# A change to a kernel

A Trainium2 kernel in Tile for eight cores. Each change is traced through the code before it is run; then its result is given, and at the end why.

## The inputs

From the reference program:

~~~python
D_MODEL = 1024
BATCH = 1
SEQ = 256
DEPTH = 2
MEM_LEN = 256
EPS = 1e-6
MIX_WIDTH = D_MODEL
GROUP_WIDTH = MIX_WIDTH // 4
GLA_HEADS = 4
GLA_DV = GROUP_WIDTH // GLA_HEADS
GLA_DK = GLA_DV // 2
GLA_RANK = 16
GLA_TAU = 16.0
GLA_CHUNK = 64
POOL_WINDOWS = (2, 4, 8, 16)
POOL_GROUPS = len(POOL_WINDOWS)
POOL_CG = GROUP_WIDTH // POOL_GROUPS
DSA_HEADS = 4
DSA_DH = GROUP_WIDTH // DSA_HEADS
IDX_HEADS = 8
IDX_DIM = 32
DSA_TOPK_MAX = 256
DSA_QBLOCK = 128
SGU_GROUPS = 4
SGU_CHUNK = 128
SGU_CG = GROUP_WIDTH // SGU_GROUPS
REL_BUCKETS = 32
REL_MAX_DIST = 128
XA_HEADS = 4
XA_DH = 64
D_FF = 2816
N_EXPERTS = 8
TOP_K = 2
D_FF_EXPERT = 3584
IN_SPLITS = (
    GLA_HEADS * GLA_DK, GLA_HEADS * GLA_DK, GROUP_WIDTH, GROUP_WIDTH, GLA_RANK,
    GROUP_WIDTH,
    GROUP_WIDTH, GROUP_WIDTH, GROUP_WIDTH, IDX_HEADS * IDX_DIM, IDX_DIM, IDX_HEADS,
    2 * GROUP_WIDTH,
)
IN_WIDTH = sum(IN_SPLITS)
kernel_name = 'hybrid_parallel_group_block'
F32 = jnp.float32
~~~

The reference program's inputs, by name, type and shape, before any split over the cores:

~~~text
x: bfloat16 [1, 256, 1024]
mem: bfloat16 [1, 256, 1024]
rel_bias: bfloat16 [32, 4]
final_norm: bfloat16 [1024]
norm_mix: bfloat16 [2, 1024]
w_in: bfloat16 [2, 1024, 2616]
gla_wa2: bfloat16 [2, 16, 128]
gla_ba: bfloat16 [2, 128]
gla_norm: bfloat16 [2, 256]
pool_w: bfloat16 [2, 4, 64, 64]
pool_b: bfloat16 [2, 4, 64]
pool_scale: bfloat16 [2, 256]
sgu_ln_g: bfloat16 [2, 256]
sgu_ln_b: bfloat16 [2, 256]
sgu_w: bfloat16 [2, 4, 128, 128]
sgu_b: bfloat16 [2, 4, 128]
w_out: bfloat16 [2, 1024, 1024]
norm_xa: bfloat16 [2, 1024]
norm_mem: bfloat16 [2, 1024]
xa_wq: bfloat16 [2, 1024, 256]
xa_wkv: bfloat16 [2, 1024, 512]
xa_wo: bfloat16 [2, 256, 1024]
norm_ffn: bfloat16 [2, 1024]
ffn_w1: bfloat16 [1, 1024, 2816]
ffn_w3: bfloat16 [1, 1024, 2816]
ffn_w2: bfloat16 [1, 2816, 1024]
router: bfloat16 [1, 1024, 8]
moe_w1: bfloat16 [1, 8, 1024, 3584]
moe_w3: bfloat16 [1, 8, 1024, 3584]
moe_w2: bfloat16 [1, 8, 3584, 1024]
~~~

## The kernel

This version passes the check below. Parts that the changes do not touch are left out, as marked.

~~~python
import math
import numpy as np
import ml_dtypes
import concourse.bass as bass
from concourse import mybir
from concourse.kernels.custom_comms.mesh import (
    tile_mesh_allgather_device,
    tile_mesh_alltoall_device,
    tile_mesh_reducescatter_device,
)
G8 = [list(range(8))]
BF = mybir.dt.bfloat16
F16 = mybir.dt.float16
F32 = mybir.dt.float32
AF = mybir.ActivationFunctionType
OP = mybir.AluOpType
AX = mybir.AxisListType
EPS = 1e-6
NEG = -1e30
CAP = 128
ALL8 = ("core_a", "core_b", "hbm")
G4 = ("core_b", "hbm")
# ... lines 23 to 45 left out
def _rel_bucket_onehot():
    d = 255 - np.arange(512)
    n = np.maximum(d, 0)
    nf = np.maximum(n, 1).astype(np.float32)
    large = 16 + (np.log(nf / np.float32(16)) / np.float32(math.log(8.0)) * np.float32(16)).astype(np.int32)
    large = np.minimum(large, 31)
    b = np.where(n < 16, n, large)
    oh = np.zeros((33, 512), np.float32)
    vis = d >= 0
    oh[b[vis], np.arange(512)[vis]] = 8.0
    oh[32, ~vis] = -240000.0
    return oh
def _pool_band():
    out = np.zeros((8, 128, 2, 128), np.float32)
    for pid in range(8):
        hf, g = pid // 4, pid % 4
        win = (2, 4, 8, 16)[g]
        for i in range(128):
            t = hf * 128 + i
            cnt = min(t + 1, win)
            for s in range(max(0, t - win + 1), t + 1):
                out[pid, s % 128, int(s // 128 != hf), i] += 1.0 / cnt
            out[pid, i, 0, i] -= 1.0
    return out.reshape(8, 128, 256)
def kernel(tc, ins, outs):
    nc = tc.nc
    bfn = ml_dtypes.bfloat16
    ar = np.arange(128)
    ident = np.eye(128, dtype=np.float32)
    anti = np.fliplr(ident).copy()
    blk = ((ar[:, None] // 64 == ar[None, :] // 64) & (ar[:, None] <= ar[None, :])).astype(np.float32)
    triu = (ar[:, None] <= ar[None, :]).astype(np.float32)
# ... lines 78 to 83 left out
    iota1 = np.tile(np.arange(1, 257, dtype=np.float32), (128, 1))
# ... lines 85 to 94 left out
    bias_dram = nc.dram_tensor("bias_scratch", [512], BF)
    pools = []
    def mkpool(**kw):
        p = tc.tile_pool(**kw)
        pools.append(p)
        return p.__enter__()
    cp = mkpool(name="cp", bufs=1)
    wp = mkpool(name="wp", bufs=1)
    ap = mkpool(name="ap", bufs=1)
    pp = mkpool(name="pp", bufs=6, space=bass.MemoryType.PSUM)
    pq = mkpool(name="pq", bufs=2, space=bass.MemoryType.PSUM)
    side = [False]
    def ps(name="ps", dt=F32, cols=512, parts=128):
        return (pq if side[0] else pp).tile([128, 512 if dt == F32 else 1024], dt, name=name, tag="c" if side[0] else "b")
    pid_s = nc.sync.partition_id()
# ... lines 110 to 115 left out
    TABLE = (AF.Exp, AF.Ln, AF.Gelu_apprx_tanh, AF.Tanh, AF.Silu)
    def nosync(frm, to):
        tc.add_manual_dep(frm.ins, to.ins.name, mybir.DependencyInfo(mybir.DependencyClass.NoSync, mybir.DependencyReason.DATA), reason="order")
    def act_set(name):
        i = nc.scalar.preload_act_table_set(name)
        for o in seg["ops"]:
            nosync(i, o)
        seg["ops"] = []
        seg["load"] = i
    act_set("natural_log_exp_and_others")
    xt = ap.tile([32, 1024], BF, name="xt", tag="t2a")
    nc.sync.dma_start(out=xt[:], in_=ins["x"][0])
    cbt = cp.tile([128, 768], BF, name="cbt")
    nc.scalar.dma_start(out=cbt[:, 0:128], in_=c_bf[:, 0:128])
    grow0 = cp.tile([16, 128], BF, name="grow0")
    nc.sync.dma_start(out=grow0[:], in_=ins["norm_mix"].rearrange("l (k p) -> (l k) p", p=128))
    mt = ap.tile([32, 1024], BF, name="mt", tag="t2b")
    nc.scalar.dma_start(out=mt[:], in_=ins["mem"][0])
    grow = cp.tile([56, 128], BF, name="grow")
    for i, nm in enumerate(("norm_mem", "norm_xa", "norm_ffn")):
        nc.scalar.dma_start(out=grow[16 * i : 16 * i + 16, :], in_=ins[nm].rearrange("l (k p) -> (l k) p", p=128))
    nc.scalar.dma_start(out=grow[48:56, :], in_=ins["final_norm"].rearrange("(k p) -> k p", p=128))
    I_b, J_b, BLK, TRIU, STRI, ONE = (cbt[:, i * 128 : (i + 1) * 128] for i in range(6))
    epsc = cp.tile([128, 1], F32, name="epsc")
    nc.vector.memset(epsc[:], EPS)
    ONEc = cp.tile([128, 1], F32, name="onec")
    nc.vector.memset(ONEc[:], 1.0)
    ones_h = cp.tile([128, 128], F16, name="ones_h")
    nc.vector.memset(ones_h[:], 1.0)
    gT0 = cp.tile([128, 16], BF, name="gT0")
    gT = cp.tile([128, 56], BF, name="gT")
# ... lines 147 to 149 left out
    def bc(a, shape):
        return a.to_broadcast(shape)
    def pace(d, after):
        for i in after if isinstance(after, (list, tuple)) else (after,):
            if i is not None:
                tc.add_manual_dep(d.ins, i.ins.name, mybir.DependencyInfo(mybir.DependencyClass.Sync, mybir.DependencyReason.DATA), reason="pace")
    OFF = dict(aq=0, ak=128, av=256, ag=512, lr=768, bu=784, cq=1040, ck=1296, cv=1552, qi=1808, ki=2064, wi=2096, du=2104, dv=2360)
    WIN = 1256
    def load_win(l, first=None, rest=None):
        w = wp.tile([128, 8, WIN], BF, name=f"win{l}", tag="win")
        src = ins["w_in"][l]
        def ld(c0, start, n, after=None):
            v = src[:, start : start + n] if isinstance(start, int) else src[:, bass.ds(start, n)]
            i = nc.sync.dma_start(out=w[:, :, c0 : c0 + n], in_=v.rearrange("(k p) c -> p k c", p=128))
            if after is not None:
                pace(i, after)
        ld(512, OFF["qi"], 296, first)
        ld(808, OFF["dv"], 256, first)
        nc.vector.tensor_copy(w[:, :, 128:256].rearrange("p k (j c) -> p k j c", j=4), bc(w[:, :, 768:800].unsqueeze(2), [128, 8, 4, 32]))
        r = rest() if callable(rest) else rest
        ld(64, g_s * 64 + OFF["ck"], 64, first)
        ld(0, g_s * 32 + OFF["ak"], 32, first)
        ld(32, OFF["lr"], 32, first)
        ld(256, g_s * 32 + OFF["aq"], 64, first)
        ld(320, g_s * 64 + OFF["cq"], 64, first)
        ld(1064, g_s * 64 + OFF["av"], 64, r)
        ld(1128, g_s * 64 + OFF["cv"], 64, r)
        ld(1192, g_s * 64 + OFF["bu"], 64, r)
        ld(384, g_s * 64 + OFF["ag"], 64, r)
        ld(448, g_s * 64 + OFF["du"], 64, r)
        return w
    def load_wout(l, after=None):
        w = wp.tile([128, 4, 2, 1024], BF, name=f"wout{l}", tag="wout")
        src = ins["w_out"][l].rearrange("(m h g p) c -> h m p g c", m=2, h=2, g=4, p=64)
        for m in range(2):
            for h in range(2):
                pace(nc.sync.dma_start(out=w[64 * h : 64 * h + 64, :, m, :], in_=src[h, m]), after)
        return w
    def load_xw(l, after=None):
        w = wp.tile([128, 4096], BF, name=f"xw{l}", tag="xw")
        wq = w[:, 0:2048].rearrange("p (k c) -> p k c", k=8)
        wo = w[:, 2048:4096].rearrange("p (k c) -> p k c", k=2)
        pace(nc.sync.dma_start(out=wq, in_=ins["xa_wq"][l].rearrange("(k p) c -> p k c", p=128)), after)
        pace(nc.sync.dma_start(out=wo, in_=ins["xa_wo"][l].rearrange("(k p) c -> p k c", p=128)), after)
        return wq, wo
    hT = cp.tile([128, 8, 32], F32, name="hT")
    def act(out, in_, f, bias=None, scale=None, **kw):
        i = act_raw(out, in_, f, bias, scale, **kw)
        if f in TABLE:
            nosync(i, seg["load"])
            seg["ops"].append(i)
        return i
    def act_raw(out, in_, f, bias=None, scale=None, **kw):
        a = dict(kw)
        if bias is not None:
            a["bias"] = bias
        if scale is not None:
            a["scale"] = scale
        return nc.scalar.activation(out, in_, f, **a)
    def warm(src, n):
        o = side[0]
        side[0] = True
        p = ps("warm")
        side[0] = o
        v = src[:].rearrange("p k t -> p (k t)")
        for _ in range(n):
            nc.tensor.matmul(p[:, 0:256], ones_h[:], v, start=True, stop=True)
    done = {}
    def rms(src, gain, name, out_dt=F16):
        sq = ap.tile([128, 8, 32], F16, name="rms_sq", bufs=2)
        act(sq[:], src[:], AF.Square)
        p = ps("rms_ps")
        for k in range(8):
            nc.tensor.matmul(p[:, 0:32], ones_h[:], sq[:, k, :], start=k == 0, stop=k == 7)
        warm(sq, 4)
        hg = src
        if gain is not None:
            hg = ap.tile([128, 8, 32], F32, name="rms_hg", tag="rms_hg", bufs=2)
            nc.vector.tensor_tensor(out=hg[:], in0=src[:], in1=bc(gain.unsqueeze(2), [128, 8, 32]), op=OP.mult)
        ln = ap.tile([128, 32], F32, name="rms_ln", bufs=2)
        act(ln[:], p[:, 0:32], AF.Ln, bias=epsc[:], scale=1.0 / 1024)
        act(ln[:], ln[:], AF.Exp, scale=-0.5)
        o = ap.tile([128, 8, 32], out_dt, name=name, bufs=1)
        done["rms"] = nc.vector.tensor_tensor(out=o[:], in0=hg[:], in1=bc(ln[:].unsqueeze(1), [128, 8, 32]), op=OP.mult)
        return o
    def tin(src, dst):
        p = ps("tin", BF)
        for k in range(8):
            nc.tensor.transpose(p[:, 32 * k : 32 * k + 32], src[:, 128 * k : 128 * k + 128], I_b[0:32, 0:32])
        nc.vector.tensor_copy(dst[:].rearrange("p k t -> p (k t)"), p[:, 0:256])
    def gather_hn(hn, name):
        o = ap.tile([128, 8, 8, 32], F16, name="hn_all", tag="hn_all", bufs=1)
        tile_mesh_allgather_device(tc, o[:].rearrange("p r k t -> p r (k t)"), hn[:].rearrange("p k t -> p (k t)"), "R p f -> S p R f", replica_groups=G8)
        return o
# ... lines 244 to 249 left out
    hn_all = gather_hn(hn, "mix0")
    warm(hn, 8)
    side[0] = True
# ... lines 253 to 255 left out
    mT = ap.tile([128, 8, 32], F32, name="mT")
    tin(mt, mT)
    mn = rms(mT, None, "mn")
    mn_all = ap.tile([128, 8, 8, 32], F16, name="mn_all", tag="part")
    tile_mesh_allgather_device(tc, mn_all[:].rearrange("p r k t -> p r (k t)"), mn[:].rearrange("p k t -> p (k t)"), "R p f -> S p R f", replica_groups=G8)
    side[0] = False
    nc.sync.dma_start(out=cbt[:, 128:768], in_=c_bf[:, 128:768])
    SMASKt = cp.tile([128, 256], F32, name="SMASKt")
    nc.gpsimd.memset(SMASKt[:], 1.0)
    nc.gpsimd.memset(SMASKt[:].rearrange("p (c i) -> p c i", i=64)[:, :, 0:1], 0.0)
    SMASK = SMASKt[:]
    IOTAt = cp.tile([128, 256], F32, name="IOTAt")
    nc.gpsimd.iota(IOTAt[:], [[1, 256]], base=1, channel_multiplier=0, allow_small_or_imprecise_dtypes=True)
    IOTA1 = IOTAt[:]
    I_h = cp.tile([128, 128], F16, name="I_h")
    nc.gpsimd.tensor_copy(I_h[:], I_b)
    hft = cp.tile([128, 258], F32, name="hft")
    nc.sync.dma_start(out=hft[:], in_=c_hf[bass.ds(hf_s, 1), :, :].rearrange("o p c -> p (o c)"))
    CAUS, HF, NHF = hft[:, 0:256], hft[:, 256:257], hft[:, 257:258]
    band = cp.tile([128, 2, 128], BF, name="band")
    nc.sync.dma_start(out=band[:], in_=c_band[bass.ds(pid_s, 1), :, :].rearrange("o p (a t) -> p (o a) t", a=2))
    oh = cp.tile([33, 512], BF, name="oh")
    nc.sync.dma_start(out=oh[:], in_=c_oh[:, :])
    rb = cp.tile([33, 1], BF, name="rb")
    nc.vector.memset(rb[:], 1.0)
    nc.sync.dma_start(out=rb[0:32, :], in_=ins["rel_bias"][:, :])
    wa2 = cp.tile([128, 2, 32], BF, name="wa2")
    nc.sync.dma_start(out=wa2[32:48, :, :], in_=ins["gla_wa2"].rearrange("l r c -> r l c"))
    prm = cp.tile([128, 16], BF, name="prm")
# ... lines 285 to 290 left out
    prf = cp.tile([128, 16], F32, name="prf")
    nc.gpsimd.tensor_copy(prf[:], prm[:])
    plw = cp.tile([64, 2, 64], BF, name="plw")
    nc.sync.dma_start(out=plw[:], in_=ins["pool_w"].rearrange("l o c d -> c (l o) d"))
    lng = cp.tile([128, 2, 64], BF, name="lng")
    lnb = cp.tile([128, 2, 64], BF, name="lnb")
    nc.sync.dma_start(out=lng[:], in_=ins["sgu_ln_g"].rearrange("l c -> (l c)").partition_broadcast(128).rearrange("p (l c) -> p l c", l=2))
    nc.sync.dma_start(out=lnb[:], in_=ins["sgu_ln_b"].rearrange("l c -> (l c)").partition_broadcast(128).rearrange("p (l c) -> p l c", l=2))
    sgw = cp.tile([128, 2, 128], BF, name="sgw")
    nc.sync.dma_start(out=sgw[:], in_=ins["sgu_w"].rearrange("l o t s -> t (l o) s"))
    sgb = cp.tile([1, 2, 128], BF, name="sgb")
    nc.sync.dma_start(out=sgb[:], in_=ins["sgu_b"].rearrange("l o t -> o l t"))
    ZB = cp.tile([128, 128], BF, name="ZB")
    nc.gpsimd.memset(ZB[:], 0.0)
    kv_k = cp.tile([64, 2, 256], F16, name="kv_k")
    kv_v = cp.tile([128, 2, 2, 64], F16, name="kv_v")
    late = {}
    def late_loads():
        wkv = cp.tile([128, 2, 8, 64], BF, name="wkv")
        nc.sync.dma_start(out=wkv[:], in_=ins["xa_wkv"].rearrange("l (k p) c -> p l k c", p=128))
        late["wkv"] = wkv
        rtb = cp.tile([128, 8, 8], BF, name="rtb")
        nc.sync.dma_start(out=rtb[:], in_=ins["router"][0].rearrange("(k p) e -> p k e", p=128))
        rtf = cp.tile([128, 8, 8], F32, name="rtf")
        nc.gpsimd.tensor_copy(rtf[:], rtb[:])
        late["rtf"] = rtf
    def kv_compute():
        wkv = late["wkv"]
        side[0] = True
        wg = cp.tile([128, 2, 8, 64], F16, name="wkvg")
        mnc = ap.tile([128, 8, 256], F16, name="mnc", tag="hn_all")
        nc.gpsimd.tensor_copy(mnc[:].rearrange("p k (r t) -> p k r t", r=8), mn_all[:].rearrange("p r k t -> p k r t"))
        for l in range(2):
            nc.gpsimd.tensor_tensor(out=wg[:, l], in0=wkv[:, l], in1=bc(gains["norm_mem"][:, l, :].unsqueeze(2), [128, 8, 64]), op=OP.mult)
        for l in range(2):
            p = ps("kvk")
            for k in range(8):
                nc.tensor.matmul(p[0:64, 0:256], wg[:, l, k, :], mn_all[:, :, k, :], start=k == 0, stop=k == 7)
            nc.scalar.copy(kv_k[:, l, :], p[0:64, 0:256])
            p = ps("kvv")
            for a in range(2):
                for k in range(8):
                    nc.tensor.matmul(p[:, 64 * a : 64 * a + 64], mnc[:, k, 128 * a : 128 * a + 128], wg[:, l, k, :], start=k == 0, stop=k == 7)
            nc.scalar.copy(kv_v[:, l].rearrange("p a c -> p (a c)"), p[:, 0:128])
        kv12 = ap.tile([128, 6144], F16, name="kv12", tag="kv12")
        kA = kv12[0:64, 0:4096].rearrange("p (r f) -> p r f", r=8)
        vA = kv12[:, 4096:6144].rearrange("p (r f) -> p r f", r=8)
        tile_mesh_allgather_device(tc, kA, kv_k[:].rearrange("p l m -> p (l m)"), "R p f -> S p R f", replica_groups=G8)
        tile_mesh_allgather_device(tc, vA, kv_v[:].rearrange("p l a c -> p (l a c)"), "R p f -> S p R f", replica_groups=G8)
        side[0] = False
        return kA, vA
    Tb = cp.tile([128, 256], BF, name="Tb")
    def bias_prep(after):
        p = ps("bias")
        nc.tensor.matmul(p[0:1, 0:512], rb[0:33, :], oh[0:33, :], start=True, stop=True)
        bv = cp.tile([1, 512], BF, name="bv")
        nosync(nc.scalar.copy(bv[:], p[0:1, 0:512]), after)
        nc.sync.dma_start(out=bias_dram[:].unsqueeze(0), in_=bv[:])
        nc.sync.dma_start(out=Tb[:, 0:128], in_=bass.AP(bias_dram, 128, [[1, 128], [1, 128]]))
        nc.sync.dma_start(out=Tb[:, 128:256], in_=bass.AP(bias_dram, (1 - hf_s) * 256, [[1, 128], [1, 128]]))
    sgT = cp.tile([128, 2, 128], BF, name="sgT")
    def sgu_prep():
        for l in range(2):
            p = ps("sgt", BF)
            nc.tensor.transpose(p[:, 0:128], sgw[:, l, :], I_b)
            nosync(nc.vector.tensor_tensor(out=sgT[:, l, :], in0=p[:, 0:128], in1=TRIU, op=OP.mult), done["hno2"])
    m1 = ins["moe_w1"][0, 0].rearrange("(k p) f -> p k f", p=128)
    m3 = ins["moe_w3"][0, 0].rearrange("(k p) f -> p k f", p=128)
    m2 = ins["moe_w2"][0, 0].rearrange("(f p) c -> p f c", p=128)
    pieces = [(src, i) for i in range(14) for src in (m1, m3)]
    wtiles = []
    def prefetch(n, after=None):
        for _ in range(n):
            src, i = pieces[len(wtiles)]
            t = wp.tile([128, 8, 256], BF, name=f"mp{len(wtiles)}", tag=f"mp{len(wtiles)}")
            pace(nc.sync.dma_start(out=t[:], in_=src[:, :, 256 * i : 256 * i + 256]), after)
            wtiles.append(t[:])
    def prefetch_area(tag, n, after=None):
        big = wp.tile([128, n, 8, 256], BF, name="ma_" + tag, tag=tag)
        for j in range(n):
            src, i = pieces[len(wtiles)]
            pace(nc.sync.dma_start(out=big[:, j], in_=src[:, :, 256 * i : 256 * i + 256]), after)
            wtiles.append(big[:, j])
    def mixers(l, hn_all, win):
        hno = ap.tile([128, 2, 8, 128], F16, name="hno", tag="hno")
        first = nc.vector.tensor_copy(hno[:, 0].rearrange("p k (r t) -> p k r t", r=4), hn_all[:, bass.ds(hf_v * 4, 4), :, :].rearrange("p r k t -> p k r t"))
        done["hno2"] = nc.vector.tensor_copy(hno[:, 1].rearrange("p k (r t) -> p k r t", r=4), hn_all[:, bass.ds(4 - hf_v * 4, 4), :, :].rearrange("p r k t -> p k r t"))
        second = done["hno2"]
        hh = lambda k: hno[:, 0, k, :]
        def wst(c0, n, full):
            p = ps("z")
            for k in range(8):
                if full:
                    nc.tensor.matmul(p[0:n, 0:256], win[:, k, c0 : c0 + n], hno[:, :, k, :], start=k == 0, stop=k == 7)
                else:
                    nc.tensor.matmul(p[0:n, 0:128], win[:, k, c0 : c0 + n], hh(k), start=k == 0, stop=k == 7)
            return p
        qiT = ap.tile([128, 2, 128], F16, name="qiT")
        for j in range(2):
            p = wst(512 + 128 * j, 128, False)
            nc.vector.tensor_copy(qiT[:, j, :], p[:, 0:128])
        kiT = ap.tile([128, 256], F16, name="kiT")
        p = wst(128, 128, True)
        kic = nc.scalar.copy(kiT[:], p[:, 0:256])
        if l == 0:
            side[0] = True
            bias_prep(kic)
            side[0] = False
        pn2 = ps("n2")
        for k in range(8):
            nc.tensor.matmul(pn2[:, 0:264], hh(k), win[:, k, 800:1064], start=k == 0, stop=k == 7)
        wi = ap.tile([128, 8], F32, name="wi")
        nc.vector.tensor_copy(wi[:], pn2[:, 0:8])
        sc = ap.tile([128, 256], F32, name="sc")
        scw = ap.tile([128, 256], F32, name="scw")
        rl = ap.tile([128, 4, 512], F32, name="rl", tag="rl")
# ... lines 407 to 412 left out
        for h in range(8):
# ... lines 414 to 417 left out
            else:
                acc = sc if h % 2 == 0 else scw
                nc.vector.scalar_tensor_tensor(out=acc[:], in0=r, scalar=wi[:, h : h + 1], in1=CAUS if h == 0 else acc[:], op0=OP.mult, op1=OP.add)
        nc.vector.tensor_tensor(out=sc[:], in0=sc[:], in1=scw[:], op=OP.add)
        z1 = ap.tile([128, 256], F16, name="z1")
        p = wst(0, 128, True)
        nc.scalar.copy(z1[:], p[:, 0:256])
        z3 = ap.tile([128, 128], F16, name="z3")
        p = wst(256, 128, False)
        nc.scalar.copy(z3[:], p[:, 0:128])
        zt = ap.tile([128, 2, 192], F16, name="zt")
        for a in range(2):
            p = ps("n1")
            for k in range(8):
                nc.tensor.matmul(p[:, 0:192], hno[:, a, k, :], win[:, k, 1064:1256], start=k == 0, stop=k == 7)
            nc.scalar.copy(zt[:, a, :], p[:, 0:192])
        p4 = wst(384, 128, False)
        pl = ps("lg")
        nc.tensor.matmul(pl[0:32, 0:256], wa2[32:48, l, :], z1[32:48, :], start=True, stop=True)
        side[0] = True
        plg = ps("lgt")
        side[0] = False
        nc.tensor.matmul(plg[:, 0:256], J_b, Tb[:], start=True, stop=False)
        nc.tensor.matmul(plg[:, 0:256], z3[64:128, :], z1[64:128, :], start=False, stop=True)
        if l == 0:
            side[0] = True
            sgu_prep()
            side[0] = False
            late_loads()
            late["kA"], late["vA"] = kv_compute()
        gv = ap.tile([128, 256], F32, name="gv")
        act_set("gelu_apprx_tanh_and_others")
        act(gv[:], pn2[:, 8:264], AF.Gelu_apprx_tanh)
        gu = ap.tile([128, 128], F32, name="gu")
        act(gu[64:128, :], p4[64:128, 0:128], AF.Gelu_apprx_tanh)
        tg = ap.tile([64, 128], F32, name="tg")
        act(tg[:], p4[0:64, 0:128], AF.Tanh, scale=0.5)
        act_set("natural_log_exp_and_others")
        gs = ap.tile([64, 128], F32, name="gs")
        nc.vector.scalar_tensor_tensor(out=gs[:], in0=tg[:], scalar=1.0, in1=p4[0:64, 0:128], op0=OP.add, op1=OP.mult)
        nc.vector.tensor_scalar(out=gs[:], in0=gs[:], scalar1=prf[0:64, 2 + l : 3 + l], scalar2=0.5, op0=OP.mult, op1=OP.mult)
        st = ap.tile([128, 6], F32, name="st")
        nc.vector.bn_stats(out=st[:], in_=gv[:])
        mv = ap.tile([128, 2], F32, name="mv")
        nc.vector.bn_aggr(out=mv[:], in_=st[:])
        rs = ap.tile([128, 1], F32, name="rs")
        act(rs[:], mv[:, 1:2], AF.Ln, bias=epsc[:])
        act(rs[:], rs[:], AF.Exp, scale=-0.5)
        vn = ap.tile([128, 64], F32, name="vn")
        nc.vector.tensor_scalar(out=vn[:], in0=gv[:, bass.ds(g_v * 64, 64)], scalar1=mv[:, 0:1], scalar2=rs[:], op0=OP.subtract, op1=OP.mult)
        nc.gpsimd.tensor_tensor(out=vn[:], in0=vn[:], in1=lng[:, l, :], op=OP.mult)
        vnb = ap.tile([128, 64], F16, name="vnb")
        nc.gpsimd.tensor_tensor(out=vnb[:], in0=vn[:], in1=lnb[:, l, :], op=OP.add)
        oo = ap.tile([128, 2, 4, 2, 32], F16, name="oo")
        def dst(rows, m, c=0):
            return oo[rows, c, :, m, :]
        def as4(a):
            return a.rearrange("p (s t) -> p s t", s=4)
        ab = ap.tile([32, 256], F32, name="ab", tag="ab")
        act(ab[:], pl[0:32, 0:256], AF.Abs, bias=prf[0:32, l : l + 1])
        act(ab[:], ab[:], AF.Exp, scale=-1.0)
        act(ab[:], ab[:], AF.Ln, bias=ONEc[0:32, :])
        la = ap.tile([32, 256], F32, name="la", tag="la")
        nc.vector.tensor_scalar(out=la[:], in0=pl[0:32, 0:256], scalar1=prf[0:32, l : l + 1], scalar2=0.0, op0=OP.add, op1=OP.min)
        nc.vector.tensor_tensor(out=la[:], in0=la[:], in1=ab[:], op=OP.subtract)
        cs = ap.tile([32, 256], F32, name="cs", tag="cs")
        nc.vector.tensor_tensor_scan(out=cs[:], data0=SMASK[0:32, :], data1=la[:], initial=0.0, op0=OP.mult, op1=OP.add)
        pw = ps("poolp")
        for a in range(2):
            nc.tensor.matmul(pw[0:64, 0:128], zt[:, a, 128:192], band[:, a, :], start=a == 0, stop=a == 1)
        pTs = ap.tile([64, 128], F16, name="pTs")
        nc.scalar.copy(pTs[:], pw[0:64, 0:128])
        py = ps("pooly")
        nc.tensor.matmul(py[64:128, 0:128], plw[:, l, :], pTs[:], start=True, stop=True)
        nc.vector.tensor_scalar(out=dst(slice(64, 128), 0), in0=as4(py[64:128, 0:128]), scalar1=prf[64:128, 4 + l : 5 + l], scalar2=prf[64:128, 6 + l : 7 + l], op0=OP.add, op1=OP.mult)
        pm = ps("sgum")
        nc.tensor.matmul(pm[64:128, 0:128], vnb[:], sgT[:, l, :], start=True, stop=False)
        nc.tensor.matmul(pm[64:128, 0:128], ONE[0:1, 0:64], sgb[:, l, :], start=False, stop=True)
        nc.vector.tensor_tensor(out=dst(slice(64, 128), 1), in0=as4(pm[64:128, 0:128]), in1=as4(gu[64:128, :]), op=OP.mult)
        eb = ap.tile([32, 256], F32, name="eb", tag="eb")
        act(eb[:], cs[:], AF.Exp, scale=1.0 / 16)
        enb = ap.tile([32, 256], F32, name="enb", tag="enb")
        act(enb[:], cs[:], AF.Exp, scale=-1.0 / 16)
        qt = ap.tile([32, 128], BF, name="qt")
        nc.vector.scalar_tensor_tensor(out=qt[:], in0=z3[0:32, :], scalar=32.0 ** -0.5, in1=eb[:, 0:128], op0=OP.mult, op1=OP.mult)
        kt = ap.tile([32, 256], F32, name="kt")
        nc.vector.tensor_tensor(out=kt[:], in0=z1[0:32, :], in1=enb[:], op=OP.mult)
        kth = ap.tile([32, 128], BF, name="kth")
        nc.gpsimd.tensor_copy(kth[:], kt[:, 0:128])
        kd = ap.tile([32, 4, 64], F16, name="kd")
# ... lines 508 to 512 left out
        kdt = ap.tile([128, 2, 32], F16, name="kdt")
# ... lines 514 to 519 left out
        s1 = ap.tile([32, 64], F32, name="s1")
        nc.scalar.copy(s1[:], pkvA[0:32, 0:64])
        nc.vector.scalar_tensor_tensor(out=s1[:], in0=s1[:], scalar=eb[:, 255:256], in1=pkvB[0:32, 0:64], op0=OP.mult, op1=OP.add)
        sa = ap.tile([32, 64], F16, name="sa")
        nc.vector.tensor_scalar(out=sa[:], in0=s1[:], scalar1=HF[0:32, :], scalar2=1.0, op0=OP.mult, op1=OP.mult)
        sb = ap.tile([32, 64], F16, name="sb")
# ... lines 526 to 528 left out
        att = ap.tile([128, 128], F16, name="att")
# ... lines 530 to 534 left out
        osq = ap.tile([64, 128], F16, name="osq")
# ... lines 536 to 538 left out
        orr = ap.tile([64, 128], F32, name="orr")
# ... lines 540 to 543 left out
        m8 = ap.tile([128, 8], F32, name="m8")
# ... lines 545 to 549 left out
        pen = ap.tile([128, 256], F32, name="pen", tag="cs")
        nc.vector.tensor_scalar(out=pen[:], in0=scw[:], scalar1=-2e30, scalar2=-240000.0, op0=OP.is_gt, op1=OP.mult)
        lm = ap.tile([128, 256], F32, name="lm", tag="la")
        nc.vector.tensor_tensor(out=lm[:], in0=plg[:, 0:256], in1=pen[:], op=OP.add)
        prob = softmax(lm[:])
        pT = ps("pT", F16)
        for a in range(2):
            nc.tensor.transpose(pT[:, 128 * a : 128 * a + 128], prob[:, 128 * a : 128 * a + 128], I_h[:])
        pTs2 = ap.tile([128, 2, 128], F16, name="pTs2")
        nc.vector.tensor_copy(pTs2[:].rearrange("p a c -> p (a c)"), pT[:, 0:256])
        pc = ps("dsao")
        for a in range(2):
            nc.tensor.matmul(pc[0:64, 0:128], zt[:, a, 64:128], pTs2[:, a, :], start=a == 0, stop=a == 1)
        nc.gpsimd.tensor_copy(oo[64:128, 1], oo[64:128, 0])
        nc.gpsimd.tensor_copy(dst(slice(0, 64), 0, 1), dst(slice(0, 64), 0, 0))
        nc.vector.tensor_copy(dst(slice(0, 64), 1, 0), as4(pc[0:64, 0:128]))
        nc.scalar.copy(dst(slice(0, 64), 1, 1), as4(pc[0:64, 0:128]))
        return oo, first
    def softmax(lg):
        mx = ap.tile([128, 1], F32, name="sm_mx", bufs=2)
        nc.vector.tensor_reduce(out=mx[:], in_=lg, axis=AX.X, op=OP.max)
        nc.vector.tensor_scalar(out=mx[:], in0=mx[:], scalar1=-0.125, scalar2=1.0, op0=OP.mult, op1=OP.mult)
        e = ap.tile([128, 256], F32, name="sm_e", tag="ab")
        sm = ap.tile([128, 1], F32, name="sm_s", bufs=2)
        act(e[:], lg, AF.Exp, bias=mx[:], scale=0.125, accum_out=sm[:])
        nc.vector.reciprocal(out=sm[:], in_=sm[:])
        prob = ap.tile([128, 256], F16, name="sm_p", bufs=1)
        nc.vector.tensor_scalar(out=prob[:], in0=e[:], scalar1=sm[:], scalar2=1.0, op0=OP.mult, op1=OP.mult)
        return prob
    def out_proj(oo, wout):
        rec = ap.tile([128, 8, 2, 32], F16, name="orec")
        tile_mesh_alltoall_device(tc, rec[:].rearrange("p r m t -> p r (m t)"), oo[:].rearrange("p c s m t -> p (c s) (m t)"), replica_groups=G8)
        osel = ap.tile([128, 4, 2, 32], F16, name="osel")
        done["osel"] = nc.vector.tensor_copy(osel[:], rec[:, bass.ds(hf_v * 4, 4), :, :])
        p = ps("wo")
        for c in range(8):
            n = 0
            for g in range(4):
                for m in range(2):
                    nc.tensor.matmul(p[:, 32 * c : 32 * c + 32], wout[:, g, m, 128 * c : 128 * c + 128], osel[:, g, m, :], start=n == 0, stop=n == 7)
                    n += 1
        return nc.vector.tensor_tensor(out=hT[:].rearrange("p k t -> p (k t)"), in0=hT[:].rearrange("p k t -> p (k t)"), in1=p[:, 0:256], op=OP.add)
    def cross(l, xw, kA, vA):
        wq, wo = xw
        hq = rms(hT, gains["norm_xa"][:, l, :], "hn_xa")
        p = ps("xq")
        for h in range(4):
            for k in range(8):
                nc.tensor.matmul(p[0:64, 32 * h : 32 * h + 32], wq[:, k, 64 * h : 64 * h + 64], hq[:, k, :], start=k == 0, stop=k == 7)
        qs = ap.tile([64, 128], F16, name="xqs")
        nc.scalar.copy(qs[:], p[0:64, 0:128])
        plg = ps("xlg")
        for h in range(4):
            nc.tensor.matmul(plg[32 * h : 32 * h + 32, 0:256], qs[:, 32 * h : 32 * h + 32], kA[:, h, 256 * l : 256 * l + 256], start=True, stop=True, tile_position=(0, 32 * h))
        prob = softmax(plg[:, 0:256])
        pT = ps("xpT", F16)
        for a in range(2):
            nc.tensor.transpose(pT[:, 128 * a : 128 * a + 128], prob[:, 128 * a : 128 * a + 128], I_h[:])
        pTs = ap.tile([128, 2, 128], F16, name="xpTs")
        nc.vector.tensor_copy(pTs[:].rearrange("p a c -> p (a c)"), pT[:, 0:256])
        po = ps("xo")
        for h in range(4):
            r = slice(64 * (h % 2), 64 * (h % 2) + 64)
            c = slice(32 * (h // 2), 32 * (h // 2) + 32)
            for a in range(2):
                v = vA[:, 4 + h, 128 * l + 64 * a : 128 * l + 64 * a + 64]
                nc.tensor.matmul(po[r, c], v, pTs[:, a, 32 * h : 32 * h + 32], start=a == 0, stop=a == 1)
        os_ = ap.tile([128, 2, 32], F16, name="xos")
        nc.scalar.copy(os_[:].rearrange("p a t -> p (a t)"), po[:, 0:64])
        p = ps("xwo")
        for c in range(8):
            for a in range(2):
                nc.tensor.matmul(p[:, 32 * c : 32 * c + 32], wo[:, a, 128 * c : 128 * c + 128], os_[:, a, :], start=a == 0, stop=a == 1)
        return nc.vector.tensor_tensor(out=hT[:].rearrange("p k t -> p (k t)"), in0=hT[:].rearrange("p k t -> p (k t)"), in1=p[:, 0:256], op=OP.add)
    def reduce_add(part):
        rec = ap.tile([128, 8, 256], BF, name="prec", tag="hn_all")
        tile_mesh_alltoall_device(tc, rec[:], part[:].rearrange("p s k t -> p s (k t)"), replica_groups=G8)
        p = ps("rsum")
        for r in range(8):
            nc.tensor.matmul(p[:, 0:256], I_b, rec[:, r, :], start=r == 0, stop=r == 7)
        return nc.vector.tensor_tensor(out=hT[:].rearrange("p k t -> p (k t)"), in0=hT[:].rearrange("p k t -> p (k t)"), in1=p[:, 0:256], op=OP.add)
    def evac_part(part, p, c2, eng):
        src = p[:, 0:512].rearrange("p (c s t) -> p c s t", c=2, s=8)
        d = part[:, :, 2 * c2 : 2 * c2 + 2, :].rearrange("p s c t -> p c s t")
        if eng == 0:
            nc.scalar.copy(d, src)
        else:
            nc.vector.tensor_copy(d, src)
    def load_ffn(after=None):
        w = wp.tile([128, 8704], BF, name="ffn", tag="ffn")
        f1 = w[:, 0:2816].rearrange("p (k f) -> p k f", k=8)
        f3 = w[:, 2816:5632].rearrange("p (k f) -> p k f", k=8)
        f2 = w[:, 5632:8704].rearrange("p (a c) -> p a c", a=3)
        pace(nc.sync.dma_start(out=f1, in_=ins["ffn_w1"][0].rearrange("(k p) f -> p k f", p=128)), after)
        pace(nc.sync.dma_start(out=f3, in_=ins["ffn_w3"][0].rearrange("(k p) f -> p k f", p=128)), after)
        pace(nc.sync.dma_start(out=f2[:, 0:2, :], in_=ins["ffn_w2"][0, 0:256, :].rearrange("(a p) c -> p a c", p=128)), after)
        pace(nc.sync.dma_start(out=f2[0:96, 2, :], in_=ins["ffn_w2"][0, 256:352, :]), after)
        return f1, f3, f2
    def dense_ffn(hn_all, fw):
        f1, f3, f2 = fw
        act_set("silu_and_others")
        acts = ap.tile([128, 3, 256], BF, name="facts")
        for a, n in ((0, 128), (1, 128), (2, 96)):
            p = ps("fh")
            for j, w in ((0, f1), (1, f3)):
                for k in range(8):
                    done["ffn"] = nc.tensor.matmul(p[0:n, 256 * j : 256 * j + 256], w[:, k, 128 * a : 128 * a + n], hn_all[:, :, k, :], start=k == 0, stop=k == 7)
                    done.setdefault("ffn0", done["ffn"])
            s = ap.tile([128, 256], F32, name="fsilu", tag="rms_hg", bufs=2)
            act(s[0:n, :], p[0:n, 0:256], AF.Silu)
            nc.vector.tensor_tensor(out=acts[0:n, a, :], in0=s[0:n, :], in1=p[0:n, 256:512], op=OP.mult)
        act_set("natural_log_exp_and_others")
        part = ap.tile([128, 8, 8, 32], BF, name="part", tag="part")
        for c2 in range(4):
# ... lines 664 to 668 left out
            evac_part(part, p, c2, c2 % 2)
        return part
    oo, first = mixers(0, hn_all, win0)
    rtf = late["rtf"]
    kA, vA = late["kA"], late["vA"]
    wout0 = load_wout(0, first)
    xw0 = load_xw(0, first)
    fw = load_ffn(first)
    out_proj(oo, wout0)
    win1 = load_win(1, done["osel"], done["osel"])
    cross(0, xw0, kA, vA)
    hn = rms(hT, gains["norm_ffn"][:, 0, :], "hn_ffn")
    hn_all = gather_hn(hn, "ffn0")
    warm(hn, 10)
    part = dense_ffn(hn_all, fw)
    wout1 = load_wout(1, done["ffn0"])
    reduce_add(part)
    hn = rms(hT, gains["norm_mix"][:, 1, :], "hn_mix")
    hn_all = gather_hn(hn, "mix1")
    warm(hn, 10)
    oo, first = mixers(1, hn_all, win1)
    xw1 = load_xw(1, first)
    prefetch(12, first)
    out_proj(oo, wout1)
    prefetch(2, done["osel"])
    prefetch_area("ffn", 4, done["osel"])
    cross(1, xw1, kA, vA)
    act_set("natural_log_exp_and_others")
    hnf = rms(hT, gains["norm_ffn"][:, 1, :], "hn_moe", F32)
    hnh = ap.tile([128, 8, 32], F16, name="hnh")
    nc.scalar.copy(hnh[:], hnf[:])
    hnt = ap.tile([32, 1040], F16, name="hnt", tag="t2a")
    p = ps("hnt", F16)
    for k in range(8):
        nc.tensor.transpose(p[0:32, 128 * k : 128 * k + 128], hnh[:, k, :], I_h[:])
    nc.scalar.copy(hnt[:, 0:512], p[0:32, 0:512])
    nc.vector.tensor_copy(hnt[:, 512:1024], p[0:32, 512:1024])
    pr = ps("rt")
    for k in range(8):
        nc.tensor.matmul(pr[0:32, 0:8], hnf[:, k, :], rtf[:, k, :], start=k == 0, stop=k == 7)
    lgt = ap.tile([32, 8], F32, name="lgt")
    nc.vector.tensor_copy(lgt[:], pr[0:32, 0:8])
    rm8 = ap.tile([32, 8], F32, name="rm8")
    nc.vector.max(out=rm8[:], in_=lgt[:])
    nm1 = ap.tile([32, 1], F32, name="nm1")
    nc.vector.tensor_scalar(out=nm1[:], in0=rm8[:, 0:1], scalar1=-1.0, scalar2=1.0, op0=OP.mult, op1=OP.mult)
    re = ap.tile([32, 8], F32, name="re")
    act(re[:], lgt[:], AF.Exp, bias=nm1[:])
    rsel = ap.tile([32, 8], F32, name="rsel")
    rsm = ap.tile([32, 1], F32, name="rsm")
    nc.vector.scalar_tensor_tensor(out=rsel[:], in0=lgt[:], scalar=rm8[:, 1:2], in1=re[:], op0=OP.is_ge, op1=OP.mult, accum_out=rsm[:])
    nc.vector.reciprocal(out=rsm[:], in_=rsm[:])
    gsend = ap.tile([32, 8], F32, name="gsend")
# ... lines 722 to 724 left out
    hntok = ap.tile([128, 2, 1040], F16, name="hntok", tag="hn_all")
    tile_mesh_allgather_device(tc, hntok[:], hnt[:], "R (a p) f -> S (R p) a f", replica_groups=G8, sizes={"a": 2, "p": 16})
    gate = ap.tile([128, 2], F32, name="gate")
    gall = hntok[:, :, 1024:1040].rearrange("p a (h e) -> p a h e", h=2)
    got = nc.vector.tensor_tensor(out=gate[:].unsqueeze(2), in0=gall[:, :, 0, bass.ds(pid_v, 1)], in1=gall[:, :, 1, bass.ds(pid_v, 1)], op=OP.add)
    prefetch_area("win", 4, got)
    prefetch_area("wout", 4, got)
    prefetch_area("xw", 2, got)
    w2 = []
    for j in range(14):
        t = wp.tile([128, 2, 1024], BF, name=f"w2_{j}", tag=f"mp{j}")
        nc.sync.dma_start(out=t[:], in_=m2[:, 2 * j : 2 * j + 2, :])
        w2 += [t[:, 0, :], t[:, 1, :]]
    msk = ap.tile([128, 2], F32, name="msk")
    nc.vector.tensor_scalar(out=msk[:], in0=gate[:], scalar1=0.0, scalar2=1.0, op0=OP.is_gt, op1=OP.mult)
    mskb = ap.tile([128, 2], BF, name="mskb")
    nc.vector.tensor_copy(mskb[:], msk[:])
    psl = ps("slot")
    nc.tensor.matmul(psl[:, 0:2], STRI, mskb[:], start=True, stop=False)
    nc.tensor.matmul(psl[:, 1:2], ONE, mskb[:, 0:1], start=False, stop=True)
    slot = ap.tile([128, 2], F32, name="slot")
    nc.vector.scalar_tensor_tensor(out=slot[:], in0=psl[:, 0:2], scalar=1.0, in1=msk[:], op0=OP.add, op1=OP.mult)
    pcn = ps("cnt")
    for a in range(2):
        nc.tensor.matmul(pcn[0:1, 0:1], mskb[:, a : a + 1], ONE[:, 0:1], start=a == 0, stop=a == 1)
    cnt = ap.tile([1, 1], mybir.dt.int32, name="cnt")
    nc.vector.tensor_scalar(out=cnt[:], in0=pcn[0:1, 0:1], scalar1=1.0, scalar2=256.0, op0=OP.max, op1=OP.min)
    shp = {}
    def mark(eng, i):
        nosync(i, shp[eng][2])
        return i
    for nm, eng in (("pe", nc.tensor), ("act", nc.scalar), ("dve", nc.vector)):
        n = eng.value_load(cnt[0:1, 0:1], min_val=1, max_val=256)
# ... lines 758 to 760 left out
    def one(eng, v):
        return v.shape_from_register(shp[eng][0])
    def two(eng, v):
        return v.shape_from_register(shp[eng][1])
    sel = ap.tile([128, 2, 256], BF, name="sel")
    selg = ap.tile([128, 2, 256], BF, name="selg")
# ... lines 767 to 770 left out
    big = ap.tile([128, 2, 8, 256], BF, name="moebig", tag="rl")
    xg, yT = big[:, 0], big[:, 1]
    nc.gpsimd.memset(yT, 0.0)
    for h in range(4):
        p = ps("xg")
# ... lines 776 to 784 left out
    pgs = ap.tile([128, 2, 256], BF, name="pgs")
# ... lines 786 to 791 left out
    ac = ap.tile([128, 28, 256], BF, name="ac", tag="kv12")
    side[0] = True
    mh = [ps("mh") for _ in range(2)]
    side[0] = False
    ss = []
    for i, tg in enumerate(("eb", "enb")):
        sb_ = ap.tile([128, 256], F32, name=f"msilu{i}", tag=tg)
# ... lines 799 to 810 left out
    part = ap.tile([128, 8, 8, 32], BF, name="part", tag="part")
    yS = ap.tile([128, 2, 1024], BF, name="yS", tag="hno")
    for half in range(2):
        py = [ps("y") for _ in range(2)]
# ... lines 815 to 843 left out
    ot = ap.tile([32, 1024], BF, name="ot", tag="t2a")
# ... lines 845 to 849 left out
    oall = wp.tile([32, 8, 1024], BF, name="oall", tag="wout")
# ... lines 851 to 855 left out
~~~

## The check

Each version is built for the chip and then run in the instruction-level simulator with its race detector on. The run must end, and the outputs must be finite and agree with the reference within bounds. A version can fail by a data race, a semaphore race, a deadlock, NaN or inf, wrong values, a read of memory that it has not written, or a refusal by the build. The simulator fills memory that was never written with NaN and refuses most reads of bytes that still belong to an earlier tile. Tile gives a tile its slot at its first write; tiles of one tag take their slots in the order in which the code first writes them, while other ready work may be reordered; a deadlock over slots is found when the kernel is built.

## Change 1, to the kernel above

~~~diff
--- before.py
+++ after.py
@@ -101,8 +101,9 @@
     cp = mkpool(name="cp", bufs=1)
     wp = mkpool(name="wp", bufs=1)
     ap = mkpool(name="ap", bufs=1)
-    pp = mkpool(name="pp", bufs=6, space=bass.MemoryType.PSUM)
+    pp = mkpool(name="pp", bufs=5, space=bass.MemoryType.PSUM)
     pq = mkpool(name="pq", bufs=2, space=bass.MemoryType.PSUM)
+    pl1 = mkpool(name="pl1", bufs=1, space=bass.MemoryType.PSUM)
     side = [False]
     def ps(name="ps", dt=F32, cols=512, parts=128):
         return (pq if side[0] else pp).tile([128, 512 if dt == F32 else 1024], dt, name=name, tag="c" if side[0] else "b")
@@ -302,8 +303,6 @@
     nc.sync.dma_start(out=sgb[:], in_=ins["sgu_b"].rearrange("l o t -> o l t"))
     ZB = cp.tile([128, 128], BF, name="ZB")
     nc.gpsimd.memset(ZB[:], 0.0)
-    kv_k = cp.tile([64, 2, 256], F16, name="kv_k")
-    kv_v = cp.tile([128, 2, 2, 64], F16, name="kv_v")
     late = {}
     def late_loads():
         wkv = cp.tile([128, 2, 8, 64], BF, name="wkv")
@@ -318,31 +317,30 @@
         wkv = late["wkv"]
         side[0] = True
         wg = cp.tile([128, 2, 8, 64], F16, name="wkvg")
-        mnc = ap.tile([128, 8, 256], F16, name="mnc", tag="hn_all")
-        nc.gpsimd.tensor_copy(mnc[:].rearrange("p k (r t) -> p k r t", r=8), mn_all[:].rearrange("p r k t -> p k r t"))
         for l in range(2):
             nc.gpsimd.tensor_tensor(out=wg[:, l], in0=wkv[:, l], in1=bc(gains["norm_mem"][:, l, :].unsqueeze(2), [128, 8, 64]), op=OP.mult)
+        kvT = cp.tile([128, 256], F16, name="kvT")
         for l in range(2):
             p = ps("kvk")
+            r = slice(64 * l, 64 * l + 64)
             for k in range(8):
-                nc.tensor.matmul(p[0:64, 0:256], wg[:, l, k, :], mn_all[:, :, k, :], start=k == 0, stop=k == 7)
-            nc.scalar.copy(kv_k[:, l, :], p[0:64, 0:256])
-            p = ps("kvv")
-            for a in range(2):
-                for k in range(8):
-                    nc.tensor.matmul(p[:, 64 * a : 64 * a + 64], mnc[:, k, 128 * a : 128 * a + 128], wg[:, l, k, :], start=k == 0, stop=k == 7)
-            nc.scalar.copy(kv_v[:, l].rearrange("p a c -> p (a c)"), p[:, 0:128])
-        kv12 = ap.tile([128, 6144], F16, name="kv12", tag="kv12")
-        kA = kv12[0:64, 0:4096].rearrange("p (r f) -> p r f", r=8)
-        vA = kv12[:, 4096:6144].rearrange("p (r f) -> p r f", r=8)
-        tile_mesh_allgather_device(tc, kA, kv_k[:].rearrange("p l m -> p (l m)"), "R p f -> S p R f", replica_groups=G8)
-        tile_mesh_allgather_device(tc, vA, kv_v[:].rearrange("p l a c -> p (l a c)"), "R p f -> S p R f", replica_groups=G8)
+                nc.tensor.matmul(p[r, 0:256], wg[:, l, k, :], mn_all[:, :, k, :], start=k == 0, stop=k == 7)
+            nc.scalar.copy(kvT[r, :], p[r, 0:256])
+        p = ps("kvv", F16)
+        for a in range(2):
+            nc.tensor.transpose(p[:, 128 * a : 128 * a + 128], kvT[:, 128 * a : 128 * a + 128], I_h[:])
+        snd = cp.tile([128, 256], F16, name="kvsnd")
+        kvs = cp.tile([128, 256], F16, name="kvs")
+        nc.vector.tensor_scalar(out=kvs[:].rearrange("p (l a c) -> p l a c", l=2, a=2), in0=p[:, 0:256].rearrange("p (a l c) -> p l a c", l=2, a=2), scalar1=HF, scalar2=1.0, op0=OP.mult, op1=OP.mult)
+        nc.vector.scalar_tensor_tensor(out=snd[:], in0=kvT[:], scalar=NHF, in1=kvs[:], op0=OP.mult, op1=OP.add)
+        kv12 = ap.tile([128, 8, 256], F16, name="kv12", tag="kv12")
+        tile_mesh_allgather_device(tc, kv12[:], snd[:], "R p f -> S p R f", replica_groups=G8)
         side[0] = False
-        return kA, vA
+        return kv12
     Tb = cp.tile([128, 256], BF, name="Tb")
     def bias_prep(after):
         p = ps("bias")
-        nc.tensor.matmul(p[0:1, 0:512], rb[0:33, :], oh[0:33, :], start=True, stop=True)
+        nosync(nc.tensor.matmul(p[0:1, 0:512], rb[0:33, :], oh[0:33, :], start=True, stop=True), done["n2"])
         bv = cp.tile([1, 512], BF, name="bv")
         nosync(nc.scalar.copy(bv[:], p[0:1, 0:512]), after)
         nc.sync.dma_start(out=bias_dram[:].unsqueeze(0), in_=bv[:])
@@ -352,7 +350,7 @@
     def sgu_prep():
         for l in range(2):
             p = ps("sgt", BF)
-            nc.tensor.transpose(p[:, 0:128], sgw[:, l, :], I_b)
+            nosync(nc.tensor.transpose(p[:, 0:128], sgw[:, l, :], I_b), done["n2"])
             nosync(nc.vector.tensor_tensor(out=sgT[:, l, :], in0=p[:, 0:128], in1=TRIU, op=OP.mult), done["hno2"])
     m1 = ins["moe_w1"][0, 0].rearrange("(k p) f -> p k f", p=128)
     m3 = ins["moe_w3"][0, 0].rearrange("(k p) f -> p k f", p=128)
@@ -365,12 +363,14 @@
             t = wp.tile([128, 8, 256], BF, name=f"mp{len(wtiles)}", tag=f"mp{len(wtiles)}")
             pace(nc.sync.dma_start(out=t[:], in_=src[:, :, 256 * i : 256 * i + 256]), after)
             wtiles.append(t[:])
-    def prefetch_area(tag, n, after=None):
-        big = wp.tile([128, n, 8, 256], BF, name="ma_" + tag, tag=tag)
-        for j in range(n):
+    areas = {}
+    def prefetch_area(tag, n, j0, j1, after=None):
+        if tag not in areas:
+            areas[tag] = wp.tile([128, n, 8, 256], BF, name="ma_" + tag, tag=tag)
+        for j in range(j0, j1):
             src, i = pieces[len(wtiles)]
-            pace(nc.sync.dma_start(out=big[:, j], in_=src[:, :, 256 * i : 256 * i + 256]), after)
-            wtiles.append(big[:, j])
+            pace(nc.sync.dma_start(out=areas[tag][:, j], in_=src[:, :, 256 * i : 256 * i + 256]), after)
+            wtiles.append(areas[tag][:, j])
     def mixers(l, hn_all, win):
         hno = ap.tile([128, 2, 8, 128], F16, name="hno", tag="hno")
         first = nc.vector.tensor_copy(hno[:, 0].rearrange("p k (r t) -> p k r t", r=4), hn_all[:, bass.ds(hf_v * 4, 4), :, :].rearrange("p r k t -> p k r t"))
@@ -392,13 +392,9 @@
         kiT = ap.tile([128, 256], F16, name="kiT")
         p = wst(128, 128, True)
         kic = nc.scalar.copy(kiT[:], p[:, 0:256])
-        if l == 0:
-            side[0] = True
-            bias_prep(kic)
-            side[0] = False
         pn2 = ps("n2")
         for k in range(8):
-            nc.tensor.matmul(pn2[:, 0:264], hh(k), win[:, k, 800:1064], start=k == 0, stop=k == 7)
+            done["n2"] = nc.tensor.matmul(pn2[:, 0:264], hh(k), win[:, k, 800:1064], start=k == 0, stop=k == 7)
         wi = ap.tile([128, 8], F32, name="wi")
         nc.vector.tensor_copy(wi[:], pn2[:, 0:8])
         sc = ap.tile([128, 256], F32, name="sc")
@@ -434,17 +430,16 @@
         p4 = wst(384, 128, False)
         pl = ps("lg")
         nc.tensor.matmul(pl[0:32, 0:256], wa2[32:48, l, :], z1[32:48, :], start=True, stop=True)
-        side[0] = True
-        plg = ps("lgt")
-        side[0] = False
+        plg = pl1.tile([128, 512], F32, name="lgt", tag="d")
         nc.tensor.matmul(plg[:, 0:256], J_b, Tb[:], start=True, stop=False)
         nc.tensor.matmul(plg[:, 0:256], z3[64:128, :], z1[64:128, :], start=False, stop=True)
         if l == 0:
             side[0] = True
+            bias_prep(kic)
             sgu_prep()
             side[0] = False
             late_loads()
-            late["kA"], late["vA"] = kv_compute()
+            late["kv"] = kv_compute()
         gv = ap.tile([128, 256], F32, name="gv")
         act_set("gelu_apprx_tanh_and_others")
         act(gv[:], pn2[:, 8:264], AF.Gelu_apprx_tanh)
@@ -589,18 +584,19 @@
                     nc.tensor.matmul(p[:, 32 * c : 32 * c + 32], wout[:, g, m, 128 * c : 128 * c + 128], osel[:, g, m, :], start=n == 0, stop=n == 7)
                     n += 1
         return nc.vector.tensor_tensor(out=hT[:].rearrange("p k t -> p (k t)"), in0=hT[:].rearrange("p k t -> p (k t)"), in1=p[:, 0:256], op=OP.add)
-    def cross(l, xw, kA, vA):
+    def cross(l, xw, kv):
         wq, wo = xw
         hq = rms(hT, gains["norm_xa"][:, l, :], "hn_xa")
+        lr = slice(64 * l, 64 * l + 64)
         p = ps("xq")
         for h in range(4):
             for k in range(8):
-                nc.tensor.matmul(p[0:64, 32 * h : 32 * h + 32], wq[:, k, 64 * h : 64 * h + 64], hq[:, k, :], start=k == 0, stop=k == 7)
-        qs = ap.tile([64, 128], F16, name="xqs")
-        nc.scalar.copy(qs[:], p[0:64, 0:128])
+                nc.tensor.matmul(p[lr, 32 * h : 32 * h + 32], wq[:, k, 64 * h : 64 * h + 64], hq[:, k, :], start=k == 0, stop=k == 7)
+        qs = ap.tile([128, 128], F16, name="xqs")
+        nc.scalar.copy(qs[lr, :], p[lr, 0:128])
         plg = ps("xlg")
         for h in range(4):
-            nc.tensor.matmul(plg[32 * h : 32 * h + 32, 0:256], qs[:, 32 * h : 32 * h + 32], kA[:, h, 256 * l : 256 * l + 256], start=True, stop=True, tile_position=(0, 32 * h))
+            nc.tensor.matmul(plg[32 * h : 32 * h + 32, 0:256], qs[lr, 32 * h : 32 * h + 32], kv[lr, h, :], start=True, stop=True, tile_position=(64 * l, 32 * h))
         prob = softmax(plg[:, 0:256])
         pT = ps("xpT", F16)
         for a in range(2):
@@ -612,7 +608,7 @@
             r = slice(64 * (h % 2), 64 * (h % 2) + 64)
             c = slice(32 * (h // 2), 32 * (h // 2) + 32)
             for a in range(2):
-                v = vA[:, 4 + h, 128 * l + 64 * a : 128 * l + 64 * a + 64]
+                v = kv[:, 4 + h, 128 * l + 64 * a : 128 * l + 64 * a + 64]
                 nc.tensor.matmul(po[r, c], v, pTs[:, a, 32 * h : 32 * h + 32], start=a == 0, stop=a == 1)
         os_ = ap.tile([128, 2, 32], F16, name="xos")
         nc.scalar.copy(os_[:].rearrange("p a t -> p (a t)"), po[:, 0:64])
@@ -670,13 +666,14 @@
         return part
     oo, first = mixers(0, hn_all, win0)
     rtf = late["rtf"]
-    kA, vA = late["kA"], late["vA"]
+    kv = late["kv"]
     wout0 = load_wout(0, first)
     xw0 = load_xw(0, first)
     fw = load_ffn(first)
+    prefetch(4, first)
     out_proj(oo, wout0)
     win1 = load_win(1, done["osel"], done["osel"])
-    cross(0, xw0, kA, vA)
+    cross(0, xw0, kv)
     hn = rms(hT, gains["norm_ffn"][:, 0, :], "hn_ffn")
     hn_all = gather_hn(hn, "ffn0")
     warm(hn, 10)
@@ -688,11 +685,12 @@
     warm(hn, 10)
     oo, first = mixers(1, hn_all, win1)
     xw1 = load_xw(1, first)
-    prefetch(12, first)
+    prefetch(10, first)
+    prefetch_area("ffn", 4, 0, 1, first)
     out_proj(oo, wout1)
-    prefetch(2, done["osel"])
-    prefetch_area("ffn", 4, done["osel"])
-    cross(1, xw1, kA, vA)
+    prefetch_area("ffn", 4, 1, 4, done["osel"])
+    prefetch_area("win", 4, 0, 4, done["osel"])
+    cross(1, xw1, kv)
     act_set("natural_log_exp_and_others")
     hnf = rms(hT, gains["norm_ffn"][:, 1, :], "hn_moe", F32)
     hnh = ap.tile([128, 8, 32], F16, name="hnh")
@@ -727,9 +725,8 @@
     gate = ap.tile([128, 2], F32, name="gate")
     gall = hntok[:, :, 1024:1040].rearrange("p a (h e) -> p a h e", h=2)
     got = nc.vector.tensor_tensor(out=gate[:].unsqueeze(2), in0=gall[:, :, 0, bass.ds(pid_v, 1)], in1=gall[:, :, 1, bass.ds(pid_v, 1)], op=OP.add)
-    prefetch_area("win", 4, got)
-    prefetch_area("wout", 4, got)
-    prefetch_area("xw", 2, got)
+    prefetch_area("wout", 4, 0, 4, got)
+    prefetch_area("xw", 2, 0, 2, got)
     w2 = []
     for j in range(14):
         t = wp.tile([128, 2, 1024], BF, name=f"w2_{j}", tag=f"mp{j}")
~~~

### Trace

1. The hunks in order.
   - Pools: `pp` goes from 6 to 5 bufs, and a new `pl1` has one PSUM buf.
   - `kv_k` and `kv_v` are removed.
   - `kv_compute`: `mnc` goes. Both layers fill `kvT`, which is transposed and blended by `HF`/`NHF` into `snd`. One allgather fills `kv12` [128, 8, 256].
   - `bias_prep` and `sgu_prep`: their PE instructions get a NoSync edge on `done["n2"]`.
   - `prefetch_area` gains `j0, j1` and a dictionary `areas`.
   - `mixers`: the `bias_prep(kic)` call moves from after `kiT` to after the two `plg` matmuls, and `done["n2"]` is set. `plg` moves to tag "d" of `pl1`.
   - `cross`: operates on partitions `lr` and takes a single `kv`.
   - Top level: prefetch counts and places change.

2. PSUM space. Banks are 5 + 2 + 1 = 8. The Trainium skill gives 8 banks of 2 KiB per partition, and each tile is 512 F32 or 1024 16-bit elements, one bank. It fits exactly.

3. Do five `pp` slots suffice around `plg`? Held over a long stretch are `pn2` (until the Gelu), `p4` (until `gs`) and `pl` (until `la`), three slots in all. The `z` and `n1` tiles in between are each copied out by `nc.scalar.copy` or `nc.vector.tensor_copy` at once, so two slots rotate. The Gelu, `gs` and `la` need no new `pp` tile before they run. The parts with `pkvA`, `pkvB` and the expert loops are partly left out, so their peak cannot be counted.

4. SBUF growth. `kv_k` was 2·256·2 = 1024 bytes and `kv_v` 2·2·64·2 = 512 bytes per partition, 1536 together. `kvT`, `kvsnd` and `kvs` are 512 bytes each, also 1536. `kv12` shrinks to 4096 bytes, under a tag that `ac` already sets to 28·256·2 = 14336. There is no growth.

5. The kv arithmetic. For l = 0 the product lands in `p[0:64]`, for l = 1 in `p[64:128]`, each in a fresh tile whose k = 0 has `start`. `kvT` thus holds rows (l, c) and 256 memory columns.
   Transpose a puts `kvT[:, 128a:128a+128]` in `p[:, 128a:128a+128]`, so a column of `p` is 128a + 64l + c. The read view `"p (a l c) -> p l a c"` and the write view `"p (l a c) -> p l a c"` put it at 128l + 64a + c in `kvs`.
   `cross` reads `kv[:, 4 + h, 128 * l + 64 * a : ...]`, which matches. The transpose is F16 into F16 with `I_h`, unit step and even runs, as the Trainium skill on PSUM asks for 2-byte transposes. VectorE takes one PSUM input there and SBUF inputs in the second op. Engine and memory are legal.

6. The blend. Are `HF` and `NHF` 1/0 and 0/1 on all 128 rows? `hft` is loaded on 128 partitions, but the contents of `c_hf` are in left-out lines. If they are complementary, cores 0-3 send k rows and cores 4-7 send v rows, which agrees with the former reads of slots h and 4 + h. The unseen values cannot be settled further.

7. `cross` on `lr`. For l = 1, `p[64:128]` receives q, `qs[64:128]` is written, and the logits read `qs[lr]` and `kv[lr, h, :]`, both starting at partition 64. `tile_position=(64 * l, 32 * h)` gives (64, 32h), matching operand row 64 and output partition 32h. The Trainium skill asks for exactly that match. Only the written half of `qs` is read. This closes.

8. Prefetch totals. 4 + 10 = 14 `mp` tags, then "ffn" 1 + 3, "win" 4, "wout" 4 and "xw" 2, together 28 = `len(pieces)`. The order of `wtiles` is as before: mp0-13, ffn, win, wout, xw. "ffn" at the first area call comes after `dense_ffn` in code; "win" comes after `mixers(1)` has read `win1`. The tile of an area is made once, and its later pieces go to other j. No fault.

9. The moved `bias_prep`. Who writes `Tb`? The printed writes are both in `bias_prep`: `nc.sync.dma_start(out=Tb[:, 0:128], ...)` and `out=Tb[:, 128:256]`. `Tb = cp.tile([128, 256], BF, name="Tb")` only declares it. Who reads it? `nc.tensor.matmul(plg[:, 0:256], J_b, Tb[:], start=True, stop=False)`.

10. By hand for `mixers(0)` after the change: `kiT`, then `pn2`, `z1`, `z3`, `zt`, `p4`, `pl`; then `plg` is declared; then the matmul with `Tb[:]`; then the second `plg` matmul; only then `if l == 0:` with `bias_prep(kic)`. In the old code the call stood before `pn2`, so the `Tb` DMAs preceded the read. Now the first read of `Tb` stands before its first write.

11. Could the scheduler repair that by running the DMAs first? Tile derives dependencies from the access history in code order. At the matmul there is no earlier writer of `Tb`, so there is no read-after-write edge. When the DMAs are traced, they meet an earlier reader and get a write-after-read edge, which keeps them behind the matmul. The added edge in `bias_prep` on `done["n2"]` concerns only its own PE matmul and does not order the `plg` matmul after anything. So the read precedes the write on every legal schedule.

12. Could a left-out line fill `Tb`? It is declared just above `bias_prep`; the left-out stretch of `mixers` near the `rl` loop shows no printed sign of it. Nothing printed writes it earlier. `Tb` is also without a slot at that read, because a slot comes with the first write.

13. Consequence in detail. The matmul takes 256 columns of `Tb` that no instruction has filled. The simulator fills such bytes with NaN and the check counts such a read as a failure. If the read were let through, `plg` would be NaN in layer 0, and so would `lm`, `softmax` and `oo`. Layer 1 would read a filled `Tb`, but layer 0 comes first.

14. The remaining edges. `done["n2"]` is set by the last `pn2` matmul before both users, so no `KeyError` arises. `kic` exists at the moved call. In `kv_compute` the "c" tiles are each evacuated before the next but one, and `plg` no longer occupies one of the two.

15. Weighing. The certain fault is the read of `Tb` ahead of `bias_prep`, met on every schedule in `mixers(0)`. The values of `NHF` and the unseen peak of `pp` are only open points. The forecast is a failure by a read of memory never written. A refusal at build, because the tile has no slot at the read, is the nearest alternative, and NaN the next.

Verdict before the run: it reads memory that it has not written, or goes out of bounds (chance of passing: 4 in 100).

### Result

The version read memory that it had not written, or went out of bounds.

~~~text
concourse.bass_interp.WorkerFailure: Worker process crashed during simulation: 1 (exit code 1), 2 (exit code 1), 3 (exit code 1), 4 (exit code 1), 5 (exit code 1), 6 (exit code 1), 7 (exit code 1), 8 (exit code 1)
Worker 1 raised RuntimeError: Attempt to read data for sbuf tensor Tb_287 (id: 44) accessed memory that's uninitialized
(The other workers' errors are in this exception's `raised`, and on stderr.)
~~~

## Trying a fix

Steps 9 to 11 found this: `Tb` in the message is read by the first `plg` matmul before `bias_prep(kic)` fills it. The repair must restore write before read yet keep the call behind `pn2`. The other prepared tiles, `sgT` and `kv12`, are still filled before their readers.

~~~diff
--- before.py
+++ after.py
@@ -432,9 +432,12 @@
         nc.tensor.matmul(pl[0:32, 0:256], wa2[32:48, l, :], z1[32:48, :], start=True, stop=True)
         plg = pl1.tile([128, 512], F32, name="lgt", tag="d")
+        if l == 0:
+            side[0] = True
+            bias_prep(kic)
+            side[0] = False
         nc.tensor.matmul(plg[:, 0:256], J_b, Tb[:], start=True, stop=False)
         nc.tensor.matmul(plg[:, 0:256], z3[64:128, :], z1[64:128, :], start=False, stop=True)
         if l == 0:
             side[0] = True
-            bias_prep(kic)
             sgu_prep()
             side[0] = False
~~~

Both DMAs into `Tb` are now traced before the matmul, which therefore waits for them; `done["n2"]` and `kic` already exist there. The bias tile takes a "c" slot and is copied out by ScalarE, while `plg` has its own bank, so no slot cycle arises. The first fault may have hidden one in the unseen `NHF`. It is likely sound, so a pass is expected. Chance of passing: 87 in 100.

The patched version passed the check.

The pass confirms that `Tb` is now filled before its first reader, and that neither the five `pp` slots nor `NHF`, which rested on left-out lines, fails in the check; the patched version was not run on a chip. The patch cures the fault. It gives up only the call's place behind the two `plg` matmuls, and keeps it behind `pn2`.

## Why change 1 failed

The deciding rule is that Tile takes its dependencies from the access history in traced order, so a read gets no wait for a writer that the code gives later. It comes from the code order and the message. Before the change the early call of `bias_prep` protected these lines.

A chip would be harmed too: by the code, layer 0 would add whatever lay in those bytes to its attention logits. Not run on a chip.

The trace in hindsight. The forecast was right, and by the real cause: steps 9 to 11 decide it and hold. Step 12's doubt about a left-out writer is settled by the message. The version was built and ran as far as this read, so the refusal at build that step 15 named as the nearest alternative did not occur.

Step 14 rightly remarks that `plg` no longer occupies one of the two "c" slots. The tallies 5 + 2 + 1 = 8, 1536 bytes on each side, and 4 + 10 + 4 + 4 + 4 + 2 = 28 recount correctly.

Step 6 rested on the unseen `c_hf` and step 3 on unseen expert loops. The patched version keeps both pieces, and its pass settles them for the simulator.

To carry over. When a helper that fills a buffer is moved within a Tile kernel, check that its call still stands before the first traced read of that buffer, since Tile makes no read wait for a write that comes later in the code.
